# A change to a kernel

A Trainium2 kernel in raw Bass. Each change is traced through the code before it is run; then its result is given, and at the end why.

## The inputs

From the reference program:

~~~python
D_MODEL = 1024
BATCH = 1
SEQ = 1024
DEPTH = 1
N_MIXERS = 2
N_HGRN_LAYERS = (DEPTH + N_MIXERS - 1) // N_MIXERS
N_ATTN_LAYERS = (DEPTH - 1 + N_MIXERS - 1) // N_MIXERS
HGRN_HEAD_DIM = 128
HGRN_HEADS = D_MODEL // HGRN_HEAD_DIM
HGRN_CHUNK = 64
ATTN_HEADS = 16
ATTN_HEAD_DIM = D_MODEL // ATTN_HEADS
DILATED_GROUPS = ((128, 1), (512, 4), (2048, 16))
N_GROUPS = len(DILATED_GROUPS)
ATTN_BLOCK = 128
MLP_HIDDEN = 4 * D_MODEL
NORM_EPS = 1e-6
MIX_WIDTH = D_MODEL
CONV_WIDTH = MIX_WIDTH // 2
CONV_GROUPS = 8
CONV_K = 3
RET_WIDTH = MIX_WIDTH - CONV_WIDTH
RET_HEADS = 4
RET_HEAD_DIM = RET_WIDTH // RET_HEADS
RET_CHUNK = 128
ROPE_BASE = 10000.0
D_FF = 4 * D_MODEL
IN_COLS = 3 * CONV_WIDTH + 4 * RET_WIDTH
_drawn_inputs = setup_inputs
def setup_inputs(seed=0):
    out = dict(first_inputs(seed))
    for name, value in second_inputs(seed + 1).items():
        if name != "x":
            out[name + "_2"] = value
    return out
def setup_inputs(seed=0):
    import zlib
    import numpy as np
    out = dict(_drawn_inputs(seed))
    spreads = {}
    factors = {'hgrn_out_norm': 3.254, 'ret_norm_g_2': 3.215, 'norm_mlp': 2.721, 'conv_norm_g_2': 2.883}
    for name, (base, spread) in spreads.items():
        noise = np.random.default_rng([zlib.crc32(name.encode()), seed]).standard_normal(out[name].shape)
        drawn = base * np.exp(spread * noise) if base else spread * noise
        out[name] = __import__('jax').numpy.asarray(drawn.astype(out[name].dtype))
    for name, factor in factors.items():
        out[name] = (out[name] * factor).astype(out[name].dtype)
    return out
~~~

## The kernel

This version passes the check below. Parts that the changes do not touch are left out, as marked.

~~~python
from contextlib import ExitStack
import numpy as np
import concourse.bass as bass
from concourse import mybir
ALU = mybir.AluOpType
ACT = mybir.ActivationFunctionType
F32 = mybir.dt.float32
F32R = mybir.dt.float32r
U8 = mybir.dt.uint8
P = 128
D = 1024
S = 1024
KT = D // P
HALF = 512
NH = S // HALF
BLK = 128
NB = S // BLK
EPS = 1e-6
FF = 4 * D
FG = FF // D
# ... lines 21 to 34 left out
UNITS = U_MLP2 + FG * 2 * KT
HG_ORDER = ("L3", "L4", "L5", "L6", "L7", "v", "k", "back", "kv", "T", "o", "L0", "L1", "L2")
HG_OPEN = {0: ("L0", "L1", "L2"), 1: tuple(x for x in HG_ORDER if x != "back"),
# ... lines 38 to 40 left out
T_HGRN = T_NORM0 + 2
# ... lines 42 to 48 left out
T_NORM4 = T_NORM3 + 2
C_DECAY, C_XI = 0, BLK
C_ZETA, C_CHUNK = 0, 1
def hgrn_step(n, name):
    order = HG_OPEN.get(n, HG_ORDER) if isinstance(n, int) else HG_ORDER
    at = order.index(name)
    if isinstance(n, int):
        first = {0: T_HGRN, 1: T_HGRN + len(HG_OPEN[0])}.get(n, T_HGRN2 + len(HG_ORDER) * (n - 2))
        return first + at, (first + at) % 2
    return n * len(HG_ORDER) + (T_HGRN2 - 2 * len(HG_ORDER) + at), (T_HGRN2 + at) % 2
def ret_step(n, name):
    at = RET_ORDER.index(name)
    pair = at % 2
# ... lines 62 to 70 left out
def build(nc, stream, x_t, gains, conv_w, lower_bound, head_rows, head_scalars, rope, ident_in, ones_in, masks_in, out_t):
    with ExitStack() as ctx:
# ... lines 73 to 83 left out
        def sem(name):
            return ctx.enter_context(nc.semaphore(name))
        KB = 1024
        at_x, at_r0, at_r1 = room(32 * KB), room(64 * KB), room(64 * KB)
        x_res = place("x_res", [P, KT, S], at=at_x)
        x_in = place("x_in", [P, KT, S], at=at_x)
        hi = [place(f"operand{r}_hi", [P, KT, S], F32R, at=a) for r, a in enumerate((at_r0, at_r1))]
        lo = [place(f"operand{r}_lo", [P, KT, S], F32R, at=a + 32 * KB) for r, a in enumerate((at_r0, at_r1))]
        w_raw = place("w_raw", [P, 2, KT, P])
        w_hi = place("w_hi", [P, 2, KT, P], F32R)
        w_lo = place("w_lo", [P, 2, KT, P], F32R)
        inv_rms = place("inv_rms", [P, S])
        at_sum = room(4 * KB + 64)
        sq_sum = place("sq_sum", [P, NH, HALF], at=at_sum)
# ... lines 98 to 100 left out
        work = place("work", [P, 4, HALF], at=at_work)
# ... lines 102 to 108 left out
        ident = place("ident", [P, P])
        ones = place("ones", [P, 3])
        gain = place("gain", [P, 9, KT])
        lb = place("lb", [P, 5, KT])
        cw = place("cw", [P, 3, CONV_TILES])
        tok_rms = place("tok_rms", [P, 2, NB, 2])
        G_MIX1, G_MLP1, G_MIX2, G_MLP2, G_FINAL, G_OUT1, G_OUT2, G_END1, G_END1_MIX2 = range(9)
# ... lines 116 to 146 left out
        r_rms = place("end1_inv_rms", [P, S], at=a + 28 * KB)
        r_c1 = place("ret_scalars", [P, HEADS2, 2])
        prod_ps = ctx.enter_context(nc.psum_tensor("prod_ps", [P, 4, HALF], F32))
        side_ps = ctx.enter_context(nc.psum_tensor("side_ps", [P, 2, S], F32))
# ... lines 151 to 155 left out
        prod = sem("prod")
        evac = sem("evac")
        side_done = sem("side_done")
        side_taken = sem("side_taken")
# ... lines 160 to 163 left out
        x_landed = [[sem(f"x{half}_landed{k}") for k in range(KT)] for half in range(NH)]
# ... lines 165 to 167 left out
        sq_ready = sem("sq_ready")
        norm_sum = sem("norm_sum")
        var_ready = sem("var_ready")
        root_ready = sem("root_ready")
        sq_added = sem("sq_added")
        h_high = sem("h_high")
        h_ready = sem("h_ready")
        q_sig, gates, g_sig = sem("q_sig"), sem("gates"), sem("g_sig")
        qk_ready = sem("qk_ready")
        level_mixed = sem("level_mixed")
        level_fed = sem("level_fed")
        rms_paired = sem("rms_paired")
        rms_widened = sem("rms_widened")
        states_ready = sem("states_ready")
        o_kept = sem("o_kept")
        o_normed = sem("o_normed")
        o_squared = sem("o_squared")
        v_t_ready = sem("v_t_ready")
# ... lines 186 to 198 stand in the diff
            def load_unit(u, slot):
                sp.dma_start(w_raw[:, slot], stream[bass.ds(u, 1)].rearrange("u p k m -> (u p) k m")
                             ).then_inc(w_landed[slot], 16)
            def load_units(first, end):
                with sp.Fori(first // 2, end // 2) as i:
                    for slot in range(2):
                        sp.wait_ge(w_split, i * 2 + (slot - 1))
                        load_unit(i * 2 + slot, slot)
            load_unit(0, 0)
            for half in range(NH):
                for k in range(KT):
                    tok = slice(half * HALF, (half + 1) * HALF)
                    sp.dma_start(x_in[:, k, tok], x_t[k, :, tok]).then_inc(x_landed[half][k], 16)
                    if half == 0 and k == 3:
                        load_unit(1, 1)
            sp.dma_start(ones[:], ones_in).then_inc(tables_in, 16)
            sp.dma_start(ident[:], ident_in).then_inc(tables_in, 16)
            sp.dma_start(masks_f32[:], masks_in).then_inc(tables_in, 16)
            load_units(2, U_OUT1 - 2)
            sp.wait_ge(heads_done, 1)
            for k in range(KT):
                u = U_OUT1 - 2 + k
                sp.wait_ge(w_split, u - 1)
# ... lines 222 to 233 stand in the diff
                pool.wait_ge(w_landed[slot], (u - slot) * 8 + 16)
                if not (isinstance(u, int) and u < 2):
                    pool.wait_ge(prod, u * 2 - 2)
                pool.sem_inc(high_begun, 1)
                nc.gpsimd.tensor_copy(w_hi[:, slot], w_raw[:, slot]).then_inc(high_made, 1)
                pool.wait_ge(high_made, u + 1)
                for part in range(4):
                    ks = slice(part * KT // 4, (part + 1) * KT // 4)
                    low = nc.gpsimd.tensor_tensor(w_lo[:, slot, ks], w_raw[:, slot, ks],
                                                  w_hi[:, slot, ks].bitcast(F32), ALU.subtract)
                low.then_inc(w_split, 1)
            def split_after_late_start(u, slot, seen):
                pool.wait_ge(w_landed[slot], (u - slot) * 8 + 16)
                pool.wait_ge(tiles_used, seen)
                early, last = slice(0, KT - 1), slice(KT - 1, KT)
                nc.gpsimd.tensor_copy(w_hi[:, slot, early], w_raw[:, slot, early])
                pool.drain()
                nc.gpsimd.tensor_tensor(w_lo[:, slot, early], w_raw[:, slot, early],
                                        w_hi[:, slot, early].bitcast(F32), ALU.subtract)
                pool.wait_ge(prod, u * 2 - 2)
                nc.gpsimd.tensor_copy(w_hi[:, slot, last], w_raw[:, slot, last]).then_inc(high_made, 1)
                pool.drain()
                nc.gpsimd.tensor_tensor(w_lo[:, slot, last], w_raw[:, slot, last],
                                        w_hi[:, slot, last].bitcast(F32), ALU.subtract).then_inc(w_split, 1)
            def split_units(first, end):
                with pool.Fori(first // 2, end // 2) as i:
                    for slot in range(2):
                        split_unit(i * 2 + slot, slot)
            split_unit(0, 0)
            split_unit(1, 1)
            split_units(2, U_OUT1 + 2)
            split_after_late_start(U_OUT1 + 2, 0, 1)
            split_after_late_start(U_OUT1 + 3, 1, 2)
            split_units(U_OUT1 + 4, U_OUT2 + 2)
# ... lines 268 to 273 stand in the diff
                if half == 0:
                    pe.wait_ge(w_split, u + 1)
                if not (isinstance(u, int) and u < 2):
                    pe.wait_ge(evac, u * 2 + (half - 3))
            def tiles(slot, half, region, ks, count=None):
                bank = 2 * slot + half
                act = slice(half * HALF, (half + 1) * HALF)
                for k in ks:
                    if count is not None:
                        pe.wait_ge(*count(k, half))
                    w_h, w_l = w_hi[:, slot, k], w_lo[:, slot, k]
                    a_h, a_l = hi[region][:, k, act], lo[region][:, k, act]
                    nc.tensor.matmul(prod_ps[:, bank], w_h, a_h, start=(k == 0), stop=False)
                    nc.tensor.matmul(prod_ps[:, bank], w_h, a_l, start=False, stop=False)
                    last = nc.tensor.matmul(prod_ps[:, bank], w_l, a_h, start=False, stop=(k == KT - 1))
                return last
            def product(u, slot, half, region, count=None, mid=None):
                begin(u, slot, half)
                tiles(slot, half, region, range(KT // 2), count)
                if mid is not None:
                    mid()
                tiles(slot, half, region, range(KT // 2, KT), count).then_inc(prod, 1)
            def by_tile_then_half(ready, before):
                return lambda k, half: (ready, before + (2 * k + half + 1))
            def late_start(u, region, count, after):
                for b in range(4):
                    begin(u + b // 2, b // 2, b % 2)
                    last = tiles(b // 2, b % 2, region, range(KT - 1), count)
                    if b % 2:
                        last.then_inc(tiles_used, 1)
                    for step in after[b]:
                        step()
                for b in range(4):
                    tiles(b // 2, b % 2, region, [KT - 1], count).then_inc(prod, 1)
            def units(u0, pairs, region, first=0):
                with pe.Fori(first, pairs) as j:
                    for slot in range(2):
                        for half in range(NH):
                            product(j * 2 + (u0 + slot), slot, half, region)
            def all_taken(t):
                if not (isinstance(t, int) and t < 1):
                    pe.wait_ge(side_taken, t)
            def one_back(t):
                if not (isinstance(t, int) and t < 2):
                    pe.wait_ge(side_taken, t - 1)
            def blocks_128(pair, lhs, rhs, n=NB):
                for c in range(n):
                    mm = nc.tensor.matmul(side_ps[:, pair, c * BLK:(c + 1) * BLK], lhs(c), rhs(c),
                                          start=True, stop=True)
                mm.then_inc(side_done, 1)
            def turn(pair, src, chunks=range(NB)):
                for c in chunks:
                    mm = nc.tensor.transpose(side_ps[:, pair, c * BLK:(c + 1) * BLK],
                                             src[:, c * BLK:(c + 1) * BLK], ident[:])
                mm.then_inc(side_done, 1)
            def outputs(pair, v, scores, state, q):
                for c in range(NB):
                    dst = side_ps[:, pair, c * BLK:(c + 1) * BLK]
                    mm = nc.tensor.matmul(dst, scores[:, c], v[:, c], start=True, stop=(c == 0))
                    if c > 0:
                        mm = nc.tensor.matmul(dst, q[:, c * BLK:(c + 1) * BLK], state[:, c],
                                              start=False, stop=True)
                mm.then_inc(side_done, 1)
            def sums(pair, squares, groups=slice(0, 1), chunks=range(NB)):
                n = groups.stop - groups.start
                for c in chunks:
                    mm = nc.tensor.matmul(side_ps[:, pair, c * n:(c + 1) * n], squares[:, c * BLK:(c + 1) * BLK],
                                          ones[:, groups], start=True, stop=True)
                mm.then_inc(side_done, 1)
            def spread(pair, which=0, wide=None, chunks=range(NB)):
                for c in chunks:
                    src = tok_rms[:, which, c, 0:1].to_broadcast([P, P]) if wide is None else wide[:, c]
                    mm = nc.tensor.transpose(side_ps[:, pair, c * BLK:(c + 1) * BLK], src, ident[:])
                mm.then_inc(side_done, 1)
            flat_sum = sq_sum[:].rearrange("p h t -> p (h t)")
            flat_sum_g = sq_sum_g[:].rearrange("p h t -> p (h t)")
            def norm_sums(t, count, total=flat_sum, chunks=range(NB)):
                all_taken(t)
                pe.wait_ge(norm_sum, count)
                sums(t % 2, total, chunks=chunks)
            def norm_spread(t, roots, which=0, chunks=range(NB)):
                all_taken(t)
                pe.wait_ge(root_ready, roots)
                spread(t % 2, which, chunks=chunks)
# ... lines 358 to 364 left out
            def hgrn_iteration(n, par, mid_start=False):
# ... lines 366 to 369 left out
                def level(number, h, b):
                    t, pair = hgrn_step(n, f"L{number}")
# ... lines 372 to 379 left out
                    for j in range(NB // 2):
# ... lines 381 to 383 left out
                        mm = nc.tensor.matmul(side_ps[:, pair, j * BLK:(j + 1) * BLK], h_mix[:, j], moving,
                                              start=True, stop=True)
                    mm.then_inc(side_done, 1)
                def older_levels(number):
                    return lambda: attend and level(number, head, prev)
                def level7_and_v():
                    if attend:
                        level(7, head, prev)
                        t, pair = hgrn_step(n, "v")
# ... lines 393 to 395 left out
                def turn_k_and_back():
                    if attend:
                        t, pair = hgrn_step(n, "k")
# ... lines 399 to 401 left out
                    if older:
                        t, pair = hgrn_step(n, "back")
# ... lines 404 to 406 left out
                def chunk_kv():
                    if attend:
                        t, pair = hgrn_step(n, "kv")
                        all_taken(t)
                        blocks_128(pair, lambda c: h_k_t[:, c], lambda c: h_v[:, c], NB - 1)
                def turn_scores():
                    if attend:
                        t, pair = hgrn_step(n, "T")
                        one_back(t)
                        turn(pair, h_s[:].rearrange("p c t -> p (c t)"), range(1, NB, 2))
                def out():
                    if attend:
                        t, pair = hgrn_step(n, "o")
# ... lines 420 to 439 left out
            tiles(0, 0, 0, range(KT), x_count).then_inc(prod, 1)
            begin(1, 1, 0)
            tiles(1, 0, 0, range(KT))
            tiles(0, 1, 0, range(KT), x_count).then_inc(prod, 1)
# ... lines 444 to 447 left out
            tiles(1, 1, 0, range(KT // 2, KT)).then_inc(prod, 2)
# ... lines 449 to 486 left out
            def ret_old(n, name):
                t, pair = ret_step(n, name)
# ... lines 489 to 500 left out
            def ret_new(n, name):
                t, pair = ret_step(n, name)
# ... lines 503 to 513 left out
            def ret_iteration(n, par, first=False):
# ... lines 515 to 532 left out
                product(u + 2, s0, 1, 0, mid=None if first else lambda: ret_old(n - 1, "back"))
# ... lines 534 to 540 left out
            product(U_G2, 0, 0, 0, mid=lambda: ret_old(last_head, "v"))
            ret_old(last_head, "kv")
            product(U_G2, 0, 1, 0)
            ret_old(last_head, "o")
            product(U_G2 + 1, 1, 0, 0)
            product(U_G2 + 1, 1, 1, 0)
            product(U_G2 + 2, 0, 0, 0)
            ret_old(last_head, "back")
            product(U_G2 + 2, 0, 1, 0)
            for half in range(NH):
                product(U_G2 + 3, 1, half, 0)
            def conv_sums(j):
                t = T_CONV + 2 * j
                all_taken(t)
                pe.wait_ge(o_squared, HEADS1 + HEADS2 + 1 + j)
                sums(t % 2, o_sq, slice(1, 3))
            def conv_spread(j):
                t = T_CONV + 2 * j + 1
                all_taken(t)
                pe.wait_ge(rms_widened, j + 1)
                spread(t % 2, wide=wide_rms)
            for j in range(CONV_TILES):
                for part in range(3):
                    u = U_CONV + 3 * j + part
                    product(u, u % 2, 0, 0)
                    if j and part == 1:
                        conv_spread(j - 1)
                    product(u, u % 2, 1, 0, mid=(lambda: conv_sums(j - 1)) if j and part == 0 else None)
            late_start(U_OUT2, 1, by_tile_then_half(u_ready, 64),
                       [[], [lambda: conv_sums(CONV_TILES - 1)], [lambda: conv_spread(CONV_TILES - 1)], []])
# ... lines 571 to 587 stand in the diff
                return slice(half * HALF, (half + 1) * HALF)
            def bank(slot, half):
                return prod_ps[:, 2 * slot + half]
            def wait_prod(u, half):
                dve.wait_ge(prod, u * 2 + (half + 1))
            def taken_step(t, pair):
                dve.wait_ge(side_done, t + 1)
                return side_ps[:, pair]
            def factor(t, chunks=slice(0, NB)):
                nc.vector.tensor_scalar(one_norm[:, chunks], taken_step(t, t % 2)[:, chunks], 1.0 / D, EPS,
                                        ALU.mult, ALU.add).then_inc(side_taken, 1)
                dve.drain()
                nc.vector.reciprocal(one_norm[:, chunks], one_norm[:, chunks]).then_inc(var_ready, 1)
            def take_norm(t):
                factor(t)
                nc.vector.tensor_copy(inv_rms[:], taken_step(t + 1, (t + 1) % 2)).then_inc(side_taken, 1)
                dve.drain()
            def scaled(dst, u, slot, half):
                wait_prod(u, half)
                nc.vector.tensor_tensor(dst, bank(slot, half), inv_rms[:, tokens(half)], ALU.mult
                                        ).then_inc(evac, 1)
            nc.vector.memset(sq_sum[:], 0.0)
            dve.wait_ge(gains_in, 16)
            def add_squares(half, slot, total, count):
                dve.wait_ge(sq_ready, count)
                return nc.vector.tensor_tensor(total[:, half], total[:, half], work[:, slot], ALU.add)
            def low_part(src, m, half, region, gain_row, count):
                dve.wait_ge(u_high, count)
                nc.vector.scalar_tensor_tensor(
                    lo[region][:, m, tokens(half)], src[:, m, tokens(half)], gain[:, gain_row, m:m + 1],
                    hi[region][:, m, tokens(half)].bitcast(F32), ALU.mult, ALU.subtract
                ).then_inc(u_ready, 1)
            for half in range(NH):
                for k in range(KT):
# ... lines 622 to 627 left out
                    add_squares(half, n % 4, sq_sum, n + 1).then_inc(sq_added, 1)
            dve.drain()
            dve.sem_inc(norm_sum, 1)
# ... lines 631 to 641 left out
            nc.vector.tensor_copy(inv_rms[:], taken_step(T_NORM0 + 1, (T_NORM0 + 1) % 2)).then_inc(side_taken, 1)
# ... lines 643 to 660 left out
            def norm_factor(count):
# ... lines 662 to 667 left out
                nc.vector.reciprocal(one_norm, one_norm).then_inc(var_ready, 1)
            def normed(roots):
                dve.wait_ge(root_ready, roots)
# ... lines 671 to 673 left out
            def hgrn_iteration(n, par):
# ... lines 675 to 679 left out
                def take(name):
                    return taken_step(*hgrn_step(n, name))
# ... lines 682 to 697 left out
                def level(b, number):
                    scores = take(f"L{number}").rearrange("p (c t) -> p c t", c=NB)
                    grow(b, number)
                    if number == 0:
                        nc.vector.tensor_tensor(h_s[:], scores, ident[:].unsqueeze(1).to_broadcast(
                            [P, NB, BLK]), ALU.mult).then_inc(side_taken, 1)
                    else:
                        h, pairs = 1 << (number - 1), BLK >> number
                        for odd in range(2):
# ... lines 707 to 711 left out
                            last = nc.vector.copy_predicated(
                                kept, mask.to_broadcast([P, NB // 2, pairs, h]),
                                new.rearrange("p j (n h) -> p j n h", h=h))
                        last.then_inc(side_taken, 1)
# ... lines 716 to 749 left out
                if attend:
                    nc.vector.tensor_copy(h_v[:].rearrange("p c v -> p (c v)"), take("v")).then_inc(side_taken, 1)
                group(2)
                third(1)
                if attend:
                    nc.vector.tensor_copy(h_k_t[:].rearrange("p c k -> p (c k)"), take("k")
                                          ).then_inc(side_taken, 1)
                if older:
                    o_at = ho[:, n - 2] if static else ho[:, bass.ds(n - 2, 1)].rearrange("p a s -> p (a s)")
                    nc.vector.tensor_copy(o_at, take("back")).then_inc(side_taken, 1)
                second(2)
                if attend:
                    kv = take("kv").rearrange("p (c v) -> p c v", c=NB)
                    nc.vector.tensor_copy(h_state[:, 1], kv[:, 0])
                    for c in range(1, NB - 1):
                        dve.drain()
                        last = nc.vector.scalar_tensor_tensor(
                            h_state[:, c + 1], h_state[:, c], h_d[LEVELS - 1][:, c:c + 1], kv[:, c],
                            ALU.mult, ALU.add)
                    last.then_inc(side_taken, 1)
                    dve.drain()
                    dve.sem_inc(states_ready, 1)
                group(3)
                if attend:
                    turned = take("T").rearrange("p (c t) -> p c t", c=NB)
                    nc.vector.tensor_copy(h_s[:, 1::2], turned[:, 1::2]).then_inc(side_taken, 1)
# ... lines 776 to 784 left out
                if attend:
                    nc.vector.tensor_copy(o_keep[:], take("o")).then_inc(side_taken, 1)
                    dve.drain()
                    dve.sem_inc(o_kept, 1)
# ... lines 789 to 801 left out
                if project:
                    dve.drain()
                    dve.sem_inc(v_t_ready, 1)
# ... lines 805 to 818 left out
            nc.vector.tensor_copy(ho[:, HEADS1 - 1], taken_step(T_HGRN_END, T_HGRN_END % 2)
                                  ).then_inc(side_taken, 1)
            dve.drain()
            dve.sem_inc(heads_done, 1)
# ... lines 823 to 828 left out
            def advance(u0, make_operand, gain_row, high_before, sq_before, reload=False, with_gain=False):
# ... lines 830 to 842 left out
                for m in range(KT):
                    for half in range(NH):
# ... lines 845 to 847 left out
                        nc.vector.tensor_tensor(x_res[:, m, tokens(half)], bank(m % 2, half),
                                                x_res[:, m, tokens(half)], ALU.add).then_inc(evac, 1)
# ... lines 850 to 853 left out
                dve.sem_inc(norm_sum, 1)
            advance(U_OUT1, True, G_MLP1, 32, 16, reload=True)
            def mlp(u0, h_before, t_norm, finish):
                take_norm(t_norm)
                def up(u, h_seen):
# ... lines 859 to 863 left out
                    for m in range(KT):
                        for half in range(NH):
                            wait_prod(u + m, half)
                            nc.vector.scalar_tensor_tensor(
                                work[:, (2 * m + half) % 4], bank(m % 2, half), 0.0,
                                inv_rms[:, tokens(half)], ALU.max, ALU.mult).then_inc(evac, 1)
# ... lines 870 to 872 left out
                with dve.Fori(0, FG - 1) as g:
                    up(g * (2 * KT) + u0, g * (2 * KT) + h_before)
                    for m in range(KT):
                        for half in range(NH):
                            wait_prod(g * (2 * KT) + (u0 + KT + m), half)
                            nc.vector.tensor_tensor(x_res[:, m, tokens(half)], bank(m % 2, half),
                                                    x_res[:, m, tokens(half)], ALU.add).then_inc(evac, 1)
# ... lines 880 to 884 left out
            nc.vector.tensor_scalar(tok_rms[:, 0, :, 0], taken_step(t, t % 2)[:, 0:NB], 1.0 / D, EPS,
                                    ALU.mult, ALU.add).then_inc(side_taken, 1)
# ... lines 887 to 889 left out
            nc.vector.scalar_tensor_tensor(tok_rms[:, 1, :, 0], taken_step(t + 1, (t + 1) % 2)[:, 0:NB], 1.0 / D,
                                           tok_rms[:, 0, :, 0], ALU.mult, ALU.mult).then_inc(side_taken, 1)
# ... lines 892 to 894 left out
            nc.vector.reciprocal(tok_rms[:, 1, :, 0], tok_rms[:, 1, :, 0]).then_inc(var_ready, 1)
            dve.wait_ge(root_ready, HEADS1 + 3)
            nc.vector.tensor_tensor(tok_rms[:, 1, :, 0], tok_rms[:, 1, :, 0], tok_rms[:, 0, :, 0], ALU.mult
                                    ).then_inc(rms_paired, 1)
            nc.vector.tensor_copy(inv_rms[:], taken_step(t + 2, (t + 2) % 2)).then_inc(side_taken, 1)
# ... lines 900 to 903 left out
            nc.vector.tensor_copy(r_rms[:], taken_step(t + 3, (t + 3) % 2)).then_inc(side_taken, 1)
# ... lines 905 to 910 left out
            def rotated(dst, u, slot, half):
                tok = tokens(half)
# ... lines 913 to 915 left out
                nc.vector.tensor_tensor(sig[upper, half], bank(slot, half)[lower], r_sin[lower, tok],
                                        ALU.mult).then_inc(evac, 1)
                dve.drain()
                nc.vector.tensor_tensor(dst[:, tok], dst[:, tok], sig[:, half], ALU.add)
            def ret_v(n):
                nc.vector.tensor_copy(r_v[:].rearrange("p c v -> p (c v)"), taken_step(*ret_step(n, "v"))
                                      ).then_inc(side_taken, 1)
# ... lines 923 to 925 left out
            def ret_states(n):
                kv = taken_step(*ret_step(n, "kv")).rearrange("p (c v) -> p c v", c=NB)
                nc.vector.tensor_copy(r_state[:, 1], kv[:, 0])
                for c in range(1, NB - 1):
                    dve.drain()
                    last = nc.vector.scalar_tensor_tensor(
                        r_state[:, c + 1], r_state[:, c], head_const(r_c1, n, C_CHUNK, C_CHUNK + 1), kv[:, c],
                        ALU.mult, ALU.add)
                last.then_inc(side_taken, 1)
                dve.drain()
                dve.sem_inc(states_ready, 1)
            def ret_out(n):
                nc.vector.tensor_copy(o_keep[:], taken_step(*ret_step(n, "o"))).then_inc(side_taken, 1)
                dve.drain()
                dve.sem_inc(o_kept, 1)
            def ret_back(n):
                o_at = ro[:, n] if isinstance(n, int) else ro[:, bass.ds(n, 1)].rearrange("p a s -> p (a s)")
                nc.vector.tensor_copy(o_at, taken_step(*ret_step(n, "back"))).then_inc(side_taken, 1)
            def ret_iteration(n, par, first=False):
# ... lines 945 to 962 left out
                dve.sem_inc(qk_ready, 1)
# ... lines 964 to 969 left out
                ).then_inc(side_taken, 1)
# ... lines 971 to 974 left out
                dve.sem_inc(v_t_ready, 1)
                nc.vector.tensor_scalar(r_k_t[:].rearrange("p c k -> p (c k)"), taken_step(*ret_step(n, "k")),
                                        head_const(r_c1, n, C_ZETA, C_ZETA + 1), None, ALU.mult
                                        ).then_inc(side_taken, 1)
# ... lines 979 to 1006 left out
            def conv_factor(j):
                t = T_CONV + 2 * j
                nc.vector.tensor_scalar(tok_rms[:, 0].rearrange("p c g -> p (c g)"),
                                        taken_step(t, t % 2)[:, 0:2 * NB], 1.0 / CONV_GROUP, EPS,
                                        ALU.mult, ALU.add).then_inc(side_taken, 1)
                dve.drain()
                nc.vector.reciprocal(tok_rms[:, 0], tok_rms[:, 0]).then_inc(var_ready, 1)
            def conv_widen(j):
                dve.wait_ge(root_ready, HEADS1 + HEADS2 + 4 + j)
# ... lines 1016 to 1018 left out
            def conv_y(j):
                t, tile = T_CONV + 2 * j + 1, HEADS2 + j
                nc.vector.scalar_tensor_tensor(o_keep[:], o_keep[:], gain[:, G_OUT2, tile:tile + 1],
                                               taken_step(t, t % 2), ALU.mult, ALU.mult).then_inc(side_taken, 1)
                dve.drain()
                dve.sem_inc(y_full, 2)
                dve.wait_ge(u_high, H + 2 * (tile + 1))
                nc.vector.tensor_tensor(lo[1][:, tile], o_keep[:], hi[1][:, tile].bitcast(F32), ALU.subtract
# ... lines 1027 to 1030 left out
            for j in range(CONV_TILES):
                u = U_CONV + 3 * j
                scaled(conv_u[:, 2:2 + HALF], u, u % 2, 0)
                if j:
                    conv_factor(j - 1)
                scaled(conv_u[:, 2 + HALF:], u, u % 2, 1)
# ... lines 1037 to 1039 left out
                for half in range(NH):
                    scaled(sig[:, half], u + 1, (u + 1) % 2, half)
                    dve.drain()
                    part = conv_u[:, 2 + half * HALF:2 + (half + 1) * HALF]
                    nc.vector.tensor_tensor(part, part, sig[:, half], ALU.mult)
# ... lines 1045 to 1047 left out
                nc.vector.tensor_scalar(o_keep[:], conv_u[:, 0:S], cw[:, 0, j:j + 1], None, ALU.mult)
                for tap in (1, 2):
                    dve.drain()
                    nc.vector.scalar_tensor_tensor(o_keep[:], conv_u[:, tap:tap + S], cw[:, tap, j:j + 1],
                                                   o_keep[:], ALU.mult, ALU.add)
                for half in range(NH):
                    scaled(sig[:, half], u + 2, u % 2, half)
                    dve.drain()
                    nc.vector.tensor_tensor(o_keep[:, tokens(half)], o_keep[:, tokens(half)], sig[:, half],
                                            ALU.mult)
                dve.drain()
                dve.sem_inc(o_kept, 1)
            conv_factor(CONV_TILES - 1)
            conv_widen(CONV_TILES - 1)
            conv_y(CONV_TILES - 1)
            advance(U_OUT2, True, G_MLP2, 80, 64)
# ... lines 1064 to 1109 stand in the diff
            act.dma_start(gain[:, 0:8], gains).then_inc(gains_in, 16)
            act.dma_start(lb[:, 0], lower_bound).then_inc(params_in, 16)
            act.dma_start(cw[:], conv_w).then_inc(params_in, 16)
            act.dma_start(r_c1[:], head_scalars).then_inc(params_in, 16)
            def tokens(half):
                return slice(half * HALF, (half + 1) * HALF)
            act.wait_ge(gains_in, 16)
            def high_part(src, m, half, gain_row):
                nc.scalar.activation(hi[0][:, m, tokens(half)], src[:, m, tokens(half)], ACT.Copy,
                                     scale=gain[:, gain_row, m:m + 1]).then_inc(u_high, 1)
            for half in range(NH):
                for k in range(KT):
                    n = half * KT + k
# ... lines 1123 to 1126 left out
                    nc.scalar.activation(work[:, n % 4], x_in[:, k, tokens(half)], ACT.Square
                                         ).then_inc(sq_ready, 1)
            def root(count, view):
                act.wait_ge(var_ready, count)
                nc.scalar.activation(view, view, ACT.Sqrt).then_inc(root_ready, 1)
            act.wait_ge(lb_step, 1)
            nc.scalar.activation(lb[:, 2], lb[:, 1], ACT.Exp).then_inc(lb_step, 1)
            root(1, one_norm)
            def sigmoid_g(u0, h, half):
                act.wait_ge(evac, 2 * (u0 + h) + half + 1)
                nc.scalar.activation(sig[:, half], g_in[:, half], ACT.Sigmoid).then_inc(g_sig, 1)
            def high_y(h, half, y_before):
                act.wait_ge(y_full, y_before + 2 * h + half + 1)
                nc.scalar.activation(hi[1][:, h, tokens(half)], g_in[:, half], ACT.Copy).then_inc(u_high, 1)
            def squares_o(count):
                act.wait_ge(o_kept, count)
                nc.scalar.activation(o_sq[:], o_keep[:], ACT.Square).then_inc(o_squared, 1)
            def gather(b, head, number):
# ... lines 1145 to 1150 left out
                nc.scalar.activation(mix[:, :, :, 1], q[:, :, 1, :, 1], ACT.Copy).then_inc(level_mixed, 1)
            def hgrn_iteration(n, par, attend=True):
                g = n * 6
                def q_sigmoid(half):
                    act.wait_ge(evac, g + (half + 1))
# ... lines 1156 to 1168 left out
                for half in range(NH):
                    act.wait_ge(evac, g + (half + 3))
# ... lines 1171 to 1205 left out
            def advance(u0, make_operand, gain_row, with_gain=False):
                for m in range(KT):
                    for half in range(NH):
                        act.wait_ge(evac, 2 * (u0 + m) + half + 1)
# ... lines 1210 to 1212 left out
                        nc.scalar.activation(work[:, slot], x_res[:, m, tokens(half)], ACT.Square
                                             ).then_inc(sq_ready, 1)
                        if with_gain:
                            nc.scalar.activation(work[:, slot + 1], x_res[:, m, tokens(half)], ACT.Square,
                                                 scale=gain[:, G_END1, m:m + 1]).then_inc(sq_ready, 1)
            advance(U_OUT1, True, G_MLP1)
            def mlp(u0, count, finish):
                root(count, one_norm)
                def up(u):
                    for m in range(KT):
                        for half in range(NH):
                            slot = (2 * m + half) % 4
                            act.wait_ge(evac, u * 2 + (2 * m + half + 1))
                            nc.scalar.activation(work[:, slot], work[:, slot], ACT.Square)
                            act.drain()
                            nc.scalar.activation(hi[1][:, m, tokens(half)], work[:, slot], ACT.Copy
# ... lines 1229 to 1234 left out
            act.wait_ge(prod, 2 * U_IN2)
# ... lines 1236 to 1238 left out
            root(HEADS1 + 3, tok_rms[:, :, :, 0])
            def ret_head(n):
                squares_o(n + (HEADS1 + 1))
                root(n + (HEADS1 + 4), one_norm)
            with act.Fori(0, HEADS2 - 1) as n:
                ret_head(n)
            for half in range(NH):
# ... lines 1246 to 1249 left out
            root(HEADS1 + HEADS2 + 3, one_norm)
            high_y(1, 0, 2 * HEADS1)
            sigmoid_g(U_G2, 1, 1)
            high_y(1, 1, 2 * HEADS1)
            for h in range(2, HEADS2):
                for half in range(NH):
                    sigmoid_g(U_G2, h, half)
                    high_y(h, half, 2 * HEADS1)
            for j in range(CONV_TILES):
                squares_o(HEADS1 + HEADS2 + 1 + j)
                root(HEADS1 + HEADS2 + 4 + j, tok_rms[:, 0])
                act.wait_ge(y_full, 2 * (HEADS1 + HEADS2 + 1 + j))
                nc.scalar.activation(hi[1][:, HEADS2 + j], o_keep[:], ACT.Copy).then_inc(u_high, 2)
# ... lines 1263 to 1274 stand in the diff
    out = np.zeros((BLK, 2, LEVELS - 1, BLK), np.float32)
    for n in range(LEVELS - 1):
        h = 1 << n
        mask = (s // (2 * h) == t // (2 * h)) & (s % (2 * h) < h) & (t % (2 * h) >= h)
        out[:, 0, n], out[:, 1, n] = mask, mask.T
    return out
def retention_constants():
    scale = np.float32(P ** -0.5)
    idx = np.arange(BLK, dtype=np.float32)
    rows = np.zeros((P, HEADS2, 2 * BLK), np.float32)
    scalars = np.zeros((P, HEADS2, 2), np.float32)
    for h in range(HEADS2):
        log_gamma = np.log(np.float32(1.0) - np.float32(2.0) ** np.float32(-5.0 - h))
        diff = idx[None, :] - idx[:, None]
        rows[:, h, C_DECAY:C_DECAY + BLK] = np.where(diff >= 0, np.exp(log_gamma * np.maximum(diff, 0)), 0) * scale
        rows[:, h, C_XI:C_XI + BLK] = np.exp(log_gamma * (idx + 1))[None]
        scalars[:, h, C_ZETA] = np.exp(log_gamma * (BLK - 1 - idx)) * scale
        scalars[:, h, C_CHUNK] = np.exp(log_gamma * BLK)
    return rows, scalars
def rotary_tables():
    half = P // 2
    freq = (np.float32(1.0) / (np.float32(10000.0) ** (np.arange(half, dtype=np.float32) / np.float32(half))))
    ang = freq.astype(np.float32)[:, None] * np.arange(S, dtype=np.float32)[None]
    cos, sin = np.cos(ang).astype(np.float32), np.sin(ang).astype(np.float32)
    return np.stack([np.concatenate([cos, cos]), np.concatenate([sin, -sin])])
def unit(w, row, col):
    return w[row:row + D, col:col + P].reshape(KT, P, P).transpose(1, 0, 2)
def by_tile(v):
    return np.asarray(v).reshape(-1, P).T
def kernel(**inputs):
# ... lines 1305 to 1308 left out
    stream = np.empty((UNITS, P, KT, P), np.float32)
    blocks = [(a["hgrn_w_in"][0], 0, part * D + h * P) for h in range(HEADS1) for part in range(3)]
    blocks += [(a["hgrn_w_in"][0], 0, 3 * D + h * P) for h in range(HEADS1)]
# ... lines 1312 to 1352 left out
    out_t = nc.dram_tensor("out_t", (KT, P, S), F32, kind="ExternalOutput").ap()
# ... lines 1354 to 1356 left out
~~~

## The check

Each version is built for the chip and then run in the instruction-level simulator with its race detector on. The run must end, and the outputs must be finite and agree with the reference within bounds. A version can fail by a data race, a semaphore race, a deadlock, NaN or inf, wrong values, a read of memory that it has not written, or a refusal by the build. The simulator fills memory that was never written with NaN and refuses most reads of bytes that still belong to an earlier tile.

## Change 1, to the kernel above

~~~diff
--- before.py
+++ after.py
@@ -186,13 +186,22 @@
         y_full = sem("y_full")
         heads_done = sem("heads_done")
         final_tile = sem("final_tile")
+        final_pool = sem("final_pool")
+        rms_copied = sem("rms_copied")
         stored = sem("stored")
         lb_step = sem("lb_step")
         one_norm = tok_rms[:, 0, :, 0]
         def half_chunks(half):
             return range(half * NB // 2, (half + 1) * NB // 2)
-        LAST_ORDER = [(m, half) for m in range(KT - 2) for half in range(NH)]
-        LAST_ORDER += [(m, half) for half in range(NH) for m in (KT - 2, KT - 1)]
+        LAST_TOKENS = (slice(0, HALF), slice(HALF, HALF + HALF // 2), slice(HALF + HALF // 2, S))
+        LAST_ORDER = [(m, slice(half * HALF, (half + 1) * HALF)) for m in range(KT - 2) for half in range(NH)]
+        LAST_ORDER += [(m, tok) for tok in LAST_TOKENS for m in (KT - 2, KT - 1)]
+        POOL_FINALS = 3
+        def last_product(slot, part):
+            return prod_ps[:, 2 * slot] if part == 0 else prod_ps[:, 2 * slot + part % 2, 0:HALF // 2]
+        def last_rms(part):
+            pair = (T_NORM4 + 1) % 2
+            return side_ps[:, pair, 0:HALF] if part == 0 else side_ps[:, pair, part % 2 * HALF:part % 2 * HALF + HALF // 2]
         block = ctx.enter_context(nc.Block())
         @block.sync
         def _(sp):
@@ -222,12 +231,12 @@
                 load_unit(u, u % 2)
                 sp.dma_start(x_res[:, k], x_t[k]).then_inc(x_again[k], 16)
             load_units(U_OUT1 - 2 + KT, UNITS)
-            for half in range(NH):
-                for k in range(KT):
-                    tok = slice(half * HALF, (half + 1) * HALF)
-                    sp.wait_ge(final_tile, half * KT + k + 1)
+            for part, tok in enumerate(LAST_TOKENS):
+                for k in range(POOL_FINALS if part == 2 else 0, KT):
+                    done = part * KT + k + 1 - (POOL_FINALS if part == 2 else 0)
+                    sp.wait_ge(final_tile, done)
                     sp.dma_start(out_t[k, :, tok], x_res[:, k, tok]).then_inc(stored, 16)
-            sp.wait_ge(stored, 16 * NH * KT)
+            sp.wait_ge(stored, 16 * len(LAST_TOKENS) * KT)
         @block.gpsimd
         def _(pool):
             def split_unit(u, slot):
@@ -268,6 +277,16 @@
             split_after_late_start(U_OUT2 + 2, 0, 3)
             split_after_late_start(U_OUT2 + 3, 1, 4)
             split_units(U_OUT2 + 4, UNITS)
+            last = LAST_TOKENS[2]
+            pool.wait_ge(sq_ready, 80 + 2 * POOL_FINALS)
+            for m in range(POOL_FINALS):
+                nc.gpsimd.tensor_tensor(x_res[:, m, last], x_res[:, m, last],
+                                        gain[:, G_FINAL, m:m + 1].to_broadcast([P, HALF // 2]), ALU.mult)
+            pool.wait_ge(rms_copied, 1)
+            pool.drain()
+            for m in range(POOL_FINALS):
+                nc.gpsimd.tensor_tensor(x_res[:, m, last], x_res[:, m, last], inv_rms[:, last], ALU.mult
+                                        ).then_inc(final_pool, 1)
         @block.tensor
         def _(pe):
             def begin(u, slot, half):
@@ -571,17 +590,42 @@
             units(U_OUT2, KT // 2, 1, 1)
             roots = HEADS1 + HEADS2 + CONV_TILES + 3
             mlp(U_MLP2, 80, FG * 16, T_NORM3, 4, roots + 1, left=1)
-            def end_sums(half):
-                norm_sums(T_NORM4 + 2 * half, 5 + half, chunks=half_chunks(half))
-            def end_spread(half):
-                norm_spread(T_NORM4 + 2 * half + 1, roots + 2 + half, chunks=half_chunks(half))
+            LAST_CHUNKS = [range(tok.start // BLK, tok.stop // BLK) for tok in LAST_TOKENS]
+            def end_sums(part):
+                if part == 0:
+                    all_taken(T_NORM4)
+                pe.wait_ge(norm_sum, 5 + part)
+                sums(T_NORM4 % 2, flat_sum, chunks=LAST_CHUNKS[part])
+            def end_spread(part):
+                pe.wait_ge(root_ready, roots + 2 + part)
+                for n, c in enumerate(LAST_CHUNKS[part]):
+                    mm = nc.tensor.transpose(last_rms(part)[:, n * BLK:(n + 1) * BLK],
+                                             tok_rms[:, 0, c, 0:1].to_broadcast([P, P]), ident[:])
+                mm.then_inc(side_done, 1)
+            def quarter(slot, part, ks):
+                tok = LAST_TOKENS[part]
+                for k in ks:
+                    w_h, w_l = w_hi[:, slot, k], w_lo[:, slot, k]
+                    a_h, a_l = hi[1][:, k, tok], lo[1][:, k, tok]
+                    nc.tensor.matmul(last_product(slot, part), w_h, a_h, start=(k == 0), stop=False)
+                    nc.tensor.matmul(last_product(slot, part), w_h, a_l, start=False, stop=False)
+                    last = nc.tensor.matmul(last_product(slot, part), w_l, a_h, start=False, stop=(k == KT - 1))
+                return last
             product(UNITS - 2, 0, 0, 1)
             product(UNITS - 1, 1, 0, 1)
-            product(UNITS - 2, 0, 1, 1, mid=lambda: end_sums(0))
+            begin(UNITS - 2, 0, 1)
+            quarter(0, 1, range(KT)).then_inc(prod, 1)
+            end_sums(0)
+            begin(UNITS - 1, 1, 1)
+            quarter(1, 1, range(KT)).then_inc(prod, 1)
             end_spread(0)
-            product(UNITS - 1, 1, 1, 1)
+            quarter(0, 2, range(KT)).then_inc(prod, 1)
             end_sums(1)
+            quarter(1, 2, range(KT // 2))
             end_spread(1)
+            quarter(1, 2, range(KT // 2, KT)).then_inc(prod, 1)
+            end_sums(2)
+            end_spread(2)
         @block.vector
         def _(dve):
             def tokens(half):
@@ -1064,46 +1108,63 @@
             def last_advance(u0):
                 dve.drain()
                 nc.vector.memset(sq_sum[:], 0.0)
-                tokens_of = [slice(h * NB // 2, (h + 1) * NB // 2) for h in range(NH)]
+                flat = sq_sum[:].rearrange("p h t -> p (h t)")
+                chunks_of = [slice(tok.start // BLK, tok.stop // BLK) for tok in LAST_TOKENS]
                 def take(n):
-                    m, half = LAST_ORDER[n]
+                    m, tok = LAST_ORDER[n]
                     dve.wait_ge(prod, 2 * u0 + n + 1)
-                    nc.vector.tensor_tensor(x_res[:, m, tokens(half)], bank(m % 2, half),
-                                            x_res[:, m, tokens(half)], ALU.add).then_inc(evac, 1)
+                    product = bank(m % 2, n % 2) if m < KT - 2 else last_product(m % 2, LAST_TOKENS.index(tok))
+                    nc.vector.tensor_tensor(x_res[:, m, tok], product, x_res[:, m, tok], ALU.add).then_inc(evac, 1)
                 def add(n):
-                    if n and LAST_ORDER[n - 1][1] == LAST_ORDER[n][1]:
+                    tok = LAST_ORDER[n][1]
+                    if n and LAST_ORDER[n - 1][1].start <= tok.start < LAST_ORDER[n - 1][1].stop:
                         dve.drain()
-                    add_squares(LAST_ORDER[n][1], 2 * ((n + 1) % 2), sq_sum, 81 + n)
-                def half_summed():
+                    dve.wait_ge(sq_ready, 81 + n)
+                    nc.vector.tensor_tensor(flat[:, tok], flat[:, tok],
+                                            work[:, 2 * ((n + 1) % 2), 0:tok.stop - tok.start], ALU.add)
+                def summed():
                     dve.drain()
                     dve.sem_inc(norm_sum, 1)
-                def finals(half, tiles):
-                    t = T_NORM4 + 2 * half + 1
-                    rms = taken_step(t, t % 2)[:, tokens(half)]
+                def rms_factor(part):
+                    chunks = chunks_of[part]
+                    dve.wait_ge(side_done, T_NORM4 + 2 * part + 1)
+                    nc.vector.tensor_scalar(one_norm[:, chunks], side_ps[:, T_NORM4 % 2, chunks], 1.0 / D, EPS,
+                                            ALU.mult, ALU.add)
+                    dve.drain()
+                    nc.vector.reciprocal(one_norm[:, chunks], one_norm[:, chunks]).then_inc(var_ready, 1)
+                def finals(part, tiles):
+                    tok = LAST_TOKENS[part]
+                    dve.wait_ge(side_done, T_NORM4 + 2 * part + 2)
                     for m in tiles:
                         nc.vector.scalar_tensor_tensor(
-                            x_res[:, m, tokens(half)], x_res[:, m, tokens(half)], gain[:, G_FINAL, m:m + 1],
-                            rms, ALU.mult, ALU.mult).then_inc(final_tile, 1)
-                before_last = 2 * KT - 2
-                for n in range(before_last):
+                            x_res[:, m, tok], x_res[:, m, tok], gain[:, G_FINAL, m:m + 1],
+                            last_rms(part), ALU.mult, ALU.mult).then_inc(final_tile, 1)
+                first = 2 * KT - 2
+                for n in range(first):
                     take(n)
                     if n:
                         add(n - 1)
-                add(before_last - 1)
-                half_summed()
-                factor(T_NORM4, tokens_of[0])
-                take(before_last)
-                finals(0, range(0, 4))
-                add(before_last)
-                finals(0, range(4, KT - 1))
-                take(before_last + 1)
-                finals(0, [KT - 1])
-                dve.drain()
-                dve.sem_inc(side_taken, 1)
-                add(before_last + 1)
-                half_summed()
-                factor(T_NORM4 + 2, tokens_of[1])
-                finals(1, range(KT))
+                add(first - 1)
+                summed()
+                take(first)
+                rms_factor(0)
+                add(first)
+                take(first + 1)
+                add(first + 1)
+                summed()
+                finals(0, range(0, 3))
+                take(first + 2)
+                rms_factor(1)
+                add(first + 2)
+                finals(0, range(3, KT))
+                finals(1, range(0, 2))
+                take(first + 3)
+                add(first + 3)
+                summed()
+                finals(1, range(2, 4))
+                rms_factor(2)
+                finals(1, range(4, KT))
+                finals(2, range(POOL_FINALS, KT))
             mlp(U_MLP2, FG * 16, T_NORM3, last_advance)
         @block.scalar
         def _(act):
@@ -1263,12 +1324,20 @@
             advance(U_OUT2, True, G_MLP2)
             roots = HEADS1 + HEADS2 + CONV_TILES + 3
             def last_squares(u0):
-                for n, (m, half) in enumerate(LAST_ORDER):
+                part = 0
+                for n, (m, tok) in enumerate(LAST_ORDER):
                     act.wait_ge(evac, 2 * u0 + n + 1)
-                    nc.scalar.activation(work[:, 2 * ((n + 1) % 2)], x_res[:, m, tokens(half)], ACT.Square
+                    nc.scalar.activation(work[:, 2 * ((n + 1) % 2), 0:tok.stop - tok.start], x_res[:, m, tok], ACT.Square
                                          ).then_inc(sq_ready, 1)
                     if m == KT - 1:
-                        root(roots + 2 + half, one_norm[:, half * NB // 2:(half + 1) * NB // 2])
+                        root(roots + 2 + part, one_norm[:, tok.start // BLK:tok.stop // BLK])
+                        part += 1
+                last = LAST_TOKENS[2]
+                act.wait_ge(side_done, T_NORM4 + 6)
+                nc.scalar.activation(inv_rms[:, last], last_rms(2), ACT.Copy).then_inc(rms_copied, 1)
+                for m in range(POOL_FINALS):
+                    act.wait_ge(final_pool, m + 1)
+                    act.dma_start(out_t[m, :, last], x_res[:, m, last]).then_inc(stored, 16)
             mlp(U_MLP2, roots + 1, last_squares)
 def level_masks():
     s, t = np.arange(BLK)[:, None], np.arange(BLK)[None, :]
~~~

### Trace

1. The diff, hunk by hunk.
- Hunk 1: adds `final_pool` and `rms_copied`. Splits the last tokens into parts 0:512, 512:768 and 768:1024, so `LAST_ORDER` has 12 + 6 = 18 entries. `last_product` picks `prod_ps` banks and `last_rms` picks `side_ps` columns.
- Hunk 2 (SP): stores 8 + 8 + 5 tiles and waits for `stored` ≥ 384.
- Hunk 3 (GpSimd): scales `x_res[:, 0:3, 768:1024]` by `gain`, then by `inv_rms`, and increments `final_pool`.
- Hunk 4 (TensorE): new `end_sums`, `end_spread` and `quarter`. The `all_taken` waits go, except the one in `end_sums` for part 0.
- Hunk 5 (VectorE): new `take`, `add`, `rms_factor` and `finals`. The `side_taken` increments of the tail go.
- Hunk 6 (ScalarE): three roots, a copy of `last_rms(2)` into `inv_rms`, three stores.

2. Banks. `prod_ps` is [P, 4, 512] fp32, one bank per index. `last_product` gives bank 2·slot for part 0, bank 2·slot+1 for part 1, and bank 2·slot again for part 2. `side_ps` is [P, 2, 1024] fp32, so each pair holds two banks, columns 0:512 (bank A) and 512:1024 (bank B). For the rms pair, part 0 is columns 0:512 (A), part 1 is 512:768 (B), and part 2 has 2 % 2 = 0, so columns 0:256 (A again). The sums all land in columns 0:8 of the other pair.

3. Counts. Do the totals meet?
- `stored`: SP issues 21 DMAs and ScalarE 3; 24 × 16 = 384, equal to 16 · 3 · 8.
- `final_tile`: VectorE increments 8, 8 and 5 times, parts 0, 1, 2 in tile order. For part 2, k = 3 gives done = 16 + 3 + 1 − 3 = 17 and k = 7 gives 21. Both match.
- `prod`: with u0 = UNITS − 8, `take(14)` waits 2·u0 + 15. TensorE increments in the order product (n = 12), product (13), quarter(0,1) (14), quarter(1,1) (15), quarter(0,2) (16), quarter(1,2) (17), which is `LAST_ORDER`.
- `side_done`: sums0, spread0, sums1, spread1, sums2, spread2 give T+1 to T+6 (T = `T_NORM4`), the values `rms_factor` and `finals` wait for.

4. Can the engines lock? `end_sums(0)` needs `summed()` after `add(13)`, which needs only products 12 and 13. `take(14)` needs quarter(0,1), issued before `end_sums(0)`. `end_spread(0)` needs root 0, issued by ScalarE after square 13 and released by `rms_factor(0)`, which follows `take(14)`. `add(14)` needs square 14, behind root 0, already released. `end_sums(1)` needs the second `summed()`, after `take(15)`. `end_spread(1)` needs `rms_factor(1)`, after `take(16)`, whose quarter(0,2) precedes `end_sums(1)`. `end_spread(2)` needs `rms_factor(2)`, after the third `summed()`. Every wait points backwards in some stream, so no cycle forms.

5. Reuse of `prod_ps` banks 0 and 2. `quarter(0, 2, ...)` has no `begin`. Is bank 0 free? `take(12)` reads it, and `end_sums(0)` waits `norm_sum` ≥ 5, incremented after `dve.drain()` that follows `take(12)` and `take(13)`. Both banks are released there. For quarter(0,1), `begin(UNITS - 2, 0, 1)` waits `evac` ≥ 2·u0 + 10, which covers `take(9)`, the last reader of bank 1 (m = 4, half 1). For slot 1 the wait is 2·u0 + 12, covering `take(11)` on bank 3. Closed.

6. Reuse of the sums bank. `end_sums(1)` writes columns 4:6 of the bank that `rms_factor(0)` read; its wait `norm_sum` ≥ 6 follows a drain after that read. `end_sums(2)` waits ≥ 7, drained after `rms_factor(1)`. The removed `all_taken` is replaced.

7. Reuse of rms bank A. `end_spread(2)` overwrites columns 0:256, which `finals(0)` read. It stands behind `end_sums(2)`, whose wait for `norm_sum` ≥ 7 follows the drain after `finals(0, range(3, KT))`. `finals(1, range(2, 4))` and `finals(1, range(4, KT))` may overlap that write, but they read bank B. `end_spread(1)` writes bank B while `finals(0)` reads bank A. No TensorE write meets a reader.

8. Readers of bank A after `end_spread(2)`. VectorE runs `dve.wait_ge(side_done, T_NORM4 + 2 * part + 2)`, which is T+6 for part 2, and then five `scalar_tensor_tensor` instructions reading `last_rms(2)`. ScalarE runs `act.wait_ge(side_done, T_NORM4 + 6)` and then `nc.scalar.activation(inv_rms[:, last], last_rms(2), ACT.Copy)`. Both read columns 0:256 of bank A on all 128 partitions. Does anything order one against the other? The copy increments `rms_copied`, and the only wait on it is `pool.wait_ge(rms_copied, 1)`. `finals(2, ...)` increments `final_tile`, which only SP waits for. ScalarE's last wait on VectorE is `var_ready` in root 2, raised by `rms_factor(2)`, before `finals(2)`. VectorE's last wait on ScalarE is `sq_ready` in `add(17)`, and `side_done` T+6 carries root 2, both before the copy. The Trainium skill, "PSUM — Partial Sum Buffer", states that two different engines on one bank and quadrant at once collide, a ScalarE read against a VectorE read included, and that colliding readers get wrong data. The two reads are released by one semaphore value with no edge between them: an unordered PSUM bank conflict, present in the program on every schedule.

9. GpSimd. The operands `x_res`, `gain` and `inv_rms` are in SBUF, so they are legal for that engine. `sq_ready` ≥ 86 is square n = 5 (square n raises 81 + n), so tiles m = 0, 1, 2, both halves, have been taken and squared before the in-place scale. `pool.drain()` separates the gain pass from the rms pass on the same bytes. `inv_rms[:, 768:1024]` is written by the copy before `rms_copied`. VectorE's `finals(1)` touch tokens 512:768 and `finals(2)` tiles 3 to 7, disjoint from GpSimd's region. `final_pool` ≥ m+1 gates each ScalarE store; the Trainium skill, "GPSIMD Engine Reference", says an instruction's semaphore fires once all eight cores have written.

10. `flat` and `work`. `add(14)` on 512:768 follows `add(11)` on 512:1024 with the drain of `summed()` between. `add(15)` and `add(17)` drain by the range test. Square n+2 reuses the slot that `add(n)` reads and waits `evac` from `take(n+2)`, issued after `add(n)` on VectorE: `add(14)` precedes `take(16)`, `add(15)` is drained before `take(17)`. For `add(14)`, the drain in the second `summed()` lies before `take(16)`. Sound. Earlier readers of `inv_rms` in `up` precede several drains that reach `side_done` T+6.

11. Weighing. Counts agree, no cycle exists, the operands are legal, and each TensorE reuse of a bank is closed. One fault remains: step 8, the ScalarE copy and VectorE's `finals(2)` on bank A of the rms pair with nothing between them. Both accesses are reads, so the outputs in the simulator would be right, and the failure rests on the bank rule, which counts reads against reads. The forecast is a data race in the form of a PSUM bank conflict at the end of the kernel.

Verdict before the run: it fails with a data race (chance of passing: 22 in 100).

### Result

The version failed with a data race.

~~~text
PsumBankConflict: PSUM bank conflict (core 0): Activation READ(side_ps) and the earlier DVE READ(side_ps) both use PSUM bank 6, partitions 0-31, and nothing orders them: the earlier instruction is DVE instruction #1460 and engine Activation is only synchronized with DVE instructions through #1451.
Prior Instruction I-9768 : DVE TensorScalarPtr out=[dt.float32@x_res_49_set+7936:[[8192, 128], [1, 256]]] in=[dt.float32@x_res_49_set+7936:[[8192, 128], [1, 256]], dt.float32@gain_71_set+39:[[72, 128], [1, 1]], dt.float32@side_ps_set+1024:[[2048, 128], [1, 256]]] op0=AluOpType.mult reverse0=False op1=AluOpType.mult reverse1=False apply_transpose=False is_tensor_scalar_addr=False is_scalar_tensor_tensor=True is_tensor_tensor_scan=False negate_second_output=False  update:S[final_tile]++1
Current Instruction I-10745 : ACT Activation wait:S[side_done]>=160 out=[dt.float32@inv_rms_58_set+768:[[1024, 128], [1, 256]]] in=[dt.float32@side_ps_set+1024:[[2048, 128], [1, 256]], 0, 1, 0] func=ActivationFunctionType.Copy  update:S[rms_copied]++1
~~~

## Trying a fix

Step 8 found this: I-10745 is ScalarE's copy of `last_rms(2)`, I-9768 (#1460) the tile 7 read of `finals(2)`, both in bank 6. ScalarE knows VectorE only through #1451. One edge is needed; `rms_copied` already marks the copy's completion, so VectorE can wait for it.

~~~diff
--- before.py
+++ after.py
@@ -1165,4 +1165,5 @@
                 rms_factor(2)
                 finals(1, range(4, KT))
+                dve.wait_ge(rms_copied, 1)
                 finals(2, range(POOL_FINALS, KT))
             mlp(U_MLP2, FG * 16, T_NORM3, last_advance)
~~~

The wait puts all five `finals(2)` reads after the completed copy. The copy needs `side_done` T_NORM4 + 6 and the third root, neither of which depends on `finals(2)`, so no cycle forms. No count changes, and GpSimd still waits for the same single increment. The remaining risk is a conflict that the first report hid, in the GpSimd tail or the reused product banks; the trace found those ordered. Chance of passing: 88 in 100.

The patched version passed the check.

The pass confirms that the wait on `rms_copied` supplies the missing edge and that the conflict hid no second fault that this check finds; the patched version was not run on a chip. The patch cures the fault: the copy ends before the first `finals(2)` read of bank 6. It gives up the overlap of that copy with VectorE's last five products. GpSimd's share of the finals and the split into three parts stay.

## Why change 1 failed

The deciding rule comes from the Trainium skill, "PSUM — Partial Sum Buffer": two engines on one bank and quadrant at once collide, reads against reads included. Before the change, VectorE alone read the spread factors in the printed tail, so no two engines read them.

A chip would be harmed when the reads overlap: that page reports error 1004 and mostly wrong data for colliding readers (not run).

The trace in hindsight. Step 8 decided it, and it holds. Step 7 is wrong that `finals(1, range(2, 4))` may overlap the write of `end_spread(2)`: that write waits for root 2, which waits for the `var_ready` of `rms_factor(2)`, raised after a `dve.drain()` that follows those two reads. Only `finals(1, range(4, KT))` may overlap it, and it reads bank B, so the conclusion of step 7 stands. Step 10's remark on `up` rests partly on left-out lines. The first result settles step 11's doubt: a read by one engine against a read by another on one bank and quadrant, with nothing ordering them, fails the check.

To carry over. When a change gives a PSUM result a second reader on another engine, check that a chain of semaphore waits orders the two readers or that they use different banks or different quadrants; a shared wait on the producer orders neither against the other.
